# A change to a kernel

A Trainium2 kernel in raw Bass. Each change is traced through the code before it is run; then its result is given, and at the end why.

## The inputs

From the reference program:

~~~python
D_MODEL = 1024
BATCH = 1
SEQ = 256
DEPTH = 2
N_MIXERS = 2
N_GLA_LAYERS = (DEPTH + 1) // 2
N_SB_LAYERS = DEPTH // 2
D_FF = 2816
EPS = 1e-6
GLA_HEADS = 4
GLA_DK = D_MODEL // 2
GLA_DV = D_MODEL
GLA_HK = GLA_DK // GLA_HEADS
GLA_HV = GLA_DV // GLA_HEADS
GLA_GATE_RANK = 16
GLA_GATE_TAU = 16.0
GLA_CHUNK = 64
GLA_IN_COLS = GLA_DK + GLA_DK + GLA_DV + GLA_DV + GLA_GATE_RANK
SB_HEADS = 16
SB_HD = D_MODEL // SB_HEADS
SB_QBLOCK = 128
SB_IN_COLS = 3 * D_MODEL
DEPTH_2 = 1
D_MIX = D_MODEL
D_CONV = D_MIX // 2
D_ATTN = D_MIX - D_CONV
CONV_WIDTH = 3
CONV_GROUPS = 8
HEAD_DIM = 64
V_DIM = 2 * HEAD_DIM
N_HEADS = D_ATTN // V_DIM
Q_WIDTH = N_HEADS * 2 * HEAD_DIM
D_IN = 3 * D_CONV + 2 * Q_WIDTH + N_HEADS * V_DIM
Q_BLOCK = 128
N_EXPERT_GROUPS = 4
EXPERTS_PER_GROUP = 8
TOP_K = 2
D_EXPERT = D_MODEL // 2
_drawn_inputs = setup_inputs
def setup_inputs(seed=0):
    out = dict(first_inputs(seed))
    for name, value in second_inputs(seed + 1).items():
        if name != "x":
            out[name + "_2"] = value
    return out
def setup_inputs(seed=0):
    import zlib
    import numpy as np
    out = dict(_drawn_inputs(seed))
    spreads = {}
    factors = {'conv_out_g_2': 12.511,
     'q_norm_g_2': 4.094,
     'k_norm_g_2': 4.936,
     'lambda_k2_2': 3.907,
     'attn_subln_g_2': 13.408,
     'lambda_q1_2': 2.948,
     'ffn_norm_g_2': 5.352}
    for name, (base, spread) in spreads.items():
        noise = np.random.default_rng([zlib.crc32(name.encode()), seed]).standard_normal(out[name].shape)
        drawn = base * np.exp(spread * noise) if base else spread * noise
        out[name] = __import__('jax').numpy.asarray(drawn.astype(out[name].dtype))
    for name, factor in factors.items():
        out[name] = (out[name] * factor).astype(out[name].dtype)
    return out
~~~

## The kernel

This version passes the check below. Parts that the changes do not touch are left out, as marked.

~~~python
from contextlib import ExitStack
import numpy as np
import concourse.bass as bass
from concourse import mybir
F32 = mybir.dt.float32
F32R = mybir.dt.float32r
I32 = mybir.dt.int32
U32 = mybir.dt.uint32
ALU = mybir.AluOpType
ACT = mybir.ActivationFunctionType
AX = mybir.AxisListType.X
P = 128
# ... lines 13 to 45 left out
SLOTS = 32
TILES = P // SLOTS
MAX_OVER = 2 * TOKENS // (SLOTS + 1)
BASE_BATCHES = EXPERTS // TILES
MAX_BATCHES = -(-(EXPERTS + MAX_OVER) // TILES)
ITEMS = MAX_BATCHES * TILES
# ... lines 52 to 61 left out
def build(nc, t, out):
    ctx = ExitStack()
    with ctx:
# ... lines 65 to 119 left out
        psum = ctx.enter_context(nc.psum_tensor("psum", [P, 8, BANK], F32))
# ... lines 121 to 129 left out
        both_landed = [sem(f"both_landed{i}") for i in range(TILES)]
# ... lines 131 to 151 left out
        block_summed, block_normed, block_silu, block_act, block_high = (
            sem("block_" + n) for n in ("summed", "normed", "silu", "act", "high"))
        in_first, in_copied = sem("in_first"), [sem("in_copied0"), sem("in_copied1")]
        g = {n: sem("gla_" + n) for n in ("rank", "rank_sb", "rankT", "rankT_sb", "z", "z_read", "ln", "qT", "kT", "q_sb",
                                          "k_sb", "diff", "decay", "scaled", "scores", "kept", "cross", "out", "sq", "silu", "summed", "roots", "rows",
# ... lines 157 to 160 left out
        e = {n: sem("moe_" + n) for n in ("logits", "gexp_in", "gexp", "picked", "ranks", "slots", "plan", "tables",
                                          "pick_parts", "picks", "x_turned", "x_sb", "gate_up", "silu", "act", "a_turned",
                                          "a_sb", "y_sb", "shares_turned", "shares_sb", "half_scattered", "scattered",
# ... lines 164 to 223 left out
        def ffn_loads(sp, i, after_first=lambda: None):
# ... lines 225 to 230 left out
            with sp.Fori(0, N_CHUNKS - 1) as c:
# ... lines 232 to 468 left out
        def ffn_pe(pe, i, k, k_next):
# ... lines 470 to 510 left out
            with pe.Fori(0, N_CHUNKS - 3) as c:
# ... lines 512 to 548 left out
        def ffn_act(act, i, k, k_next, aside=lambda: None):
            b, done, a_done = FIRST_PIECE[f"ffn{i}"], N_CHUNKS * i, AS * i
            def inner(number):
                act.wait_ge(a_turned, number)
                act.activation(flat(aT_high), FIRST_TURN, ACT.Copy).then_inc(a_high, 1)
# ... lines 554 to 567 left out
            inner(3 * i + 1)
            round_piece(act, b + 4)
            with act.Fori(0, N_CHUNKS - 3) as c:
# ... lines 571 to 597 left out
        def ffn_dve(dve, step, i, k, k_next, early=lambda: None, aside=lambda: None):
            b, done, a_done = FIRST_PIECE[f"ffn{i}"], N_CHUNKS * i, AS * i
            def inner(number):
                dve.wait_ge(a_high, number)
                dve.tensor_tensor(flat(aT_low), FIRST_TURN, flat(aT_high).bitcast(F32), ALU.subtract).then_inc(a_low, 1)
# ... lines 603 to 637 left out
            inner(3 * i + 1)
# ... lines 639 to 642 left out
            with dve.Fori(0, N_CHUNKS - 3) as c:
# ... lines 644 to 903 left out
        def gla_act(act, step):
# ... lines 905 to 976 left out
            for tt in range(TT):
                v = proj[:, tt, 2048:2560]
                act.activation(v, v, ACT.Silu).then_inc(g["silu"], 1)
# ... lines 980 to 996 left out
        def gla_dve(dve, step):
# ... lines 998 to 1113 left out
            for tt in range(TT):
                dve.wait_ge(g["silu"], tt + 1)
# ... lines 1116 to 1292 left out
                dve.scalar_tensor_tensor(v, unit_z(u), 0.0, v, ALU.max, ALU.add).then_inc(s["sp"], 1)
# ... lines 1294 to 1344 left out
        def both(off, n):
            return proj[:, :, off:off + n]
# ... lines 1347 to 1438 left out
        def mix_act(act, step):
# ... lines 1440 to 1447 left out
            def qk_root(i):
# ... lines 1449 to 1452 left out
                act.activation(by_tile(square[:, :]), both(QK + i * D_CONV, D_CONV), ACT.Square).then_inc(m["sq"], 1)
# ... lines 1454 to 1476 left out
            def conv_root_act():
                act.wait_ge(m["conv"], 1)
                act.activation(both(XC, D_CONV), both(CG, D_CONV), ACT.Square).then_inc(m["sq"], 1)
# ... lines 1480 to 1531 left out
        def mix_dve(dve, step):
# ... lines 1533 to 1542 left out
            def qk_norm(i):
# ... lines 1544 to 1548 left out
                v = both(QK + i * D_CONV, D_CONV).rearrange("p a (b n) -> p a b n", n=DA_HD)
# ... lines 1550 to 1581 left out
            acc = both(CG, D_CONV)
            def conv_unshifted():
                dve.wait_ge(m["u"], 1)
                dve.tensor_tensor(acc, both(XC, D_CONV), weight(2), ALU.mult)
            def conv():
# ... lines 1587 to 1594 left out
                dve.tensor_tensor(acc, acc, both(BG, D_CONV), ALU.mult).then_inc(m["conv"], 1)
            def conv_norm():
# ... lines 1597 to 1601 left out
                dve.tensor_reduce(conv_sum, both(XC, D_CONV).rearrange("p a (b n) -> p a b n", n=D_CONV // 8), AX,
# ... lines 1603 to 1632 left out
            dve.tensor_tensor(both(XC, D_CONV), both(XC, D_CONV), both(CG, D_CONV), ALU.mult).then_inc(m["u"], 1)
# ... lines 1634 to 1651 left out
                dve.wait_ge(m["root"], tt + 4)
                step(dve.reciprocal(out_stat(tt, "inverse"), out_stat(tt, "root")))
                for hd in range(DA_HEADS):
                    c = slice(hd * DA_V, (hd + 1) * DA_V)
                    ins = dve.scalar_tensor_tensor(h[:, tt, D_CONV + hd * DA_V:D_CONV + (hd + 1) * DA_V],
                                                   banks(ATTN_BANK[tt])[:, c], out_stat(tt, "inverse")[:, hd:hd + 1], sub_gain,
                                                   ALU.mult, ALU.mult)
                ins.then_inc(h_ready, 1)
            piece(14)
            for tt in range(TT):
                low_half(tt, 1, tt + 3)
            out_dve(dve, "mix_out", 8)
        def mix_pool(pool, step):
            pool.wait_ge(x_half, half_no(5, 1, 1) + 1)
            pool.memset(shifted[0][0:1, 0:D_CONV], 0.0)
            pool.memset(shifted[1][0:2, 0:D_CONV], 0.0).then_inc(m["cleared"], 1)
            loads = [(conv_w, t["conv_w_2"][0].rearrange("k n -> (k n)")), (conv_gain, t["conv_out_g_2"][0]),
                     (sub_gain, t["attn_subln_g_2"][0])]
            loads += [(lam_in[:, 64 * i:64 * i + 64], t[f"lambda_{n}_2"][0]) for i, n in enumerate(("q1", "q2", "k1", "k2"))]
            for dst, src in loads:
                pool.dma_start(dst, src.partition_broadcast(P)).then_inc(mix_loaded, 16)
            for dst, src in ((q_gain, t["q_norm_g_2"]), (k_gain, t["k_norm_g_2"])):
                for c in range(2):
                    pool.dma_start(dst[DA_HD * c:DA_HD * (c + 1), :], src.rearrange("a p -> p a"),
                                   allow_slow_non_contiguous=True).then_inc(mix_loaded, 16)
        def mix_conv_pool(pool, step):
            pool.wait_ge(m["u"], 1)
            for rows in (slice(0, EVEN_ROWS), slice(EVEN_ROWS, P)):
                for i in range(2):
                    n = i + 1
                    stop = min(rows.stop, P - n)
                    pool.dma_start(by_tile(shifted[i])[rows.start + n:stop + n, :, :],
                                   both(XC, D_CONV)[rows.start:stop, :, :]).then_inc(m["shifted"], 16)
            for i in range(2):
                n = i + 1
                for r in range(n):
                    pool.dma_start(shifted[i][r:r + 1, D_CONV:2 * D_CONV],
                                   proj[P - n + r:P - n + r + 1, 0, XC:XC + D_CONV]).then_inc(m["shifted"], 16)
        pa = route_tables[:, :]
        taken = [0]
        def take(n, dt=F32):
            taken[0] += n
            assert taken[0] <= 2 * KD * TOKENS
            v = pa[:, taken[0] - n:taken[0]]
            return v if dt is F32 else v.bitcast(dt)
        early = levels[:, :, :].rearrange("p a n -> p (a n)")
        iota, group_pad = early[:, 0:P], early[:, P:P + TT * 8]
        group_top, group_at = take(TT * 8), take(TT * 8, U32)
        group, group_other = take(TT), take(TT * GROUPS)
        group_exp, group_gate = take(TT * GROUPS), take(TT)
        mine = take(TT * EXPERTS)
        top, top_at, pick = take(TT * 8), take(TT * 8, U32), take(TT * 2)
        gap, gap_exp, share = take(TT), take(TT), take(2 * TT)
        takes, takes_any = take(2 * TT * EXPERTS), take(TT * EXPERTS)
        counts, tiles_of = take(3 * EXPERTS), take(3 * EXPERTS)
        count, rank = counts[:, 0:EXPERTS], counts[:, EXPERTS:]
        over, tile_no = tiles_of[:, 0:EXPERTS], tiles_of[:, EXPERTS:]
        over_to, over_from, tile_base = take(EXPERTS), take(EXPERTS), take(EXPERTS)
        place_in, item = take(TT * EXPERTS), take(TT * EXPERTS)
        chosen = take(2 * TT * EXPERTS)
        item_of, place_of = take(2 * TT), take(2 * TT)
        from_slot, first_slot, too_far = take(2 * TT), take(2 * TT), take(2 * TT)
        over_expert, over_test = take(MAX_OVER * EXPERTS), take(MAX_OVER * EXPERTS)
        batch_over = take(4)
        plan_f, plan = take(1 + ITEMS), take(1 + ITEMS, I32)
        hots, weighed = take(2 * TT * P), early[:, 3 * P:7 * P]
        picks, shares = take(TT * P), take(TT * TILES * P)
        batch_x = gain[:, 0, :].rearrange("p (k n) -> p k n", n=P)
        spread = gain[:, 1, :].rearrange("p (j n) -> p j n", j=TILES)
        item_gate = [square[:, i * P:(i + 1) * P] for i in range(2)]
        item_act = [square[:, (2 + i) * P:(3 + i) * P] for i in range(2)]
        item_y = [square[:, 4 * P + i * 2 * P:4 * P + (i + 1) * 2 * P] for i in range(2)]
        item_aT = early[:, 2 * P:3 * P]
        ROUTE, RANKS = banks(0), banks(6)[:, 0:3 * EXPERTS]
        CNT = TT * (GROUPS + EXPERTS)
        experts = [t[f"w_exp_{n}_2"].rearrange("o g e k n -> (o g e) k n") for n in ("gate", "up", "down")]
        BATCH_X = [banks(0), banks(1)]
        SPREAD = banks(0)
        ITEM_Y = banks(1)[:, 0:2 * P]
        SUM_Y = [banks(2, 2), banks(4, 2)]
# ... lines 1732 to 1738 stand in the diff
            dve.wait_ge(e["tables"], 1)
            step(dve.memset(group_pad, -3e38))
            dve.wait_ge(e["logits"], 1)
            n = GROUPS + EXPERTS
            lg = ROUTE[:, 0:CNT].rearrange("p (a n) -> p a n", a=TT)
            step(dve.tensor_copy(by_tile(group_pad)[:, :, 0:GROUPS], lg[:, :, 0:GROUPS]))
            for tt in range(TT):
                c = slice(8 * tt, 8 * tt + 8)
                step(dve.max(group_top[:, c], group_pad[:, c]))
                ins = dve.max_index(group_at[:, c], group_top[:, c], group_pad[:, c])
            step(ins)
            highest = by_tile(group_top)[:, :, 0:1]
            step(dve.tensor_copy(group, by_tile(group_at)[:, :, 0]))
            for tt in range(TT):
                ins = dve.tensor_scalar(group_other[:, GROUPS * tt:GROUPS * (tt + 1)], iota[:, 0:GROUPS], group[:, tt:tt + 1],
                                        NEG, ALU.not_equal, ALU.mult)
            step(ins)
            for tt in range(TT):
                other = group_other[:, GROUPS * tt:GROUPS * (tt + 1)].rearrange("p (g o) -> p g o", o=1)
                ins = dve.tensor_tensor(mine[:, EXPERTS * tt:EXPERTS * (tt + 1)].rearrange("p (g e) -> p g e", g=GROUPS),
                                        lg[:, tt, GROUPS:].rearrange("p (g e) -> p g e", g=GROUPS),
                                        other.to_broadcast([P, GROUPS, PER_GROUP]), ALU.add)
            step(ins)
            for tt in range(TT):
                c = slice(8 * tt, 8 * tt + 8)
                v = mine[:, EXPERTS * tt:EXPERTS * (tt + 1)]
                step(dve.max(top[:, c], v))
                ins = dve.max_index(top_at[:, c], top[:, c], v)
            step(ins)
            step(dve.tensor_copy(pick.rearrange("p (k a) -> p a k", k=2), by_tile(top_at)[:, :, 0:2]))
            def of_choices(v, n):
                return v.rearrange("p (q o) -> p q o", o=1).to_broadcast([P, 2 * TT, n])
            def for_choices(v, n):
                return v.rearrange("p (o n) -> p o n", o=1).to_broadcast([P, 2 * TT, n])
            step(dve.tensor_tensor(takes.rearrange("p (q n) -> p q n", n=EXPERTS), for_choices(iota[:, 0:EXPERTS], EXPERTS),
                                   of_choices(pick, EXPERTS), ALU.is_equal))
            half = TT * EXPERTS
            dve.tensor_tensor(takes_any, takes[:, 0:half], takes[:, half:], ALU.add).then_inc(e["picked"], 1)
            dve.tensor_tensor(by_tile(group_exp), by_tile(group_pad)[:, :, 0:GROUPS],
                              highest.to_broadcast([P, TT, GROUPS]), ALU.subtract).then_inc(e["gexp_in"], 1)
            dve.tensor_tensor(gap, by_tile(top)[:, :, 1], by_tile(top)[:, :, 0], ALU.subtract).then_inc(e["gexp_in"], 1)
            dve.tensor_scalar(first_slot, pick, float(SLOTS), None, ALU.mult)
            rstd_dve(dve, 8)
            gained_x(dve, 1)
            dve.memset(plan_f, 0.0)
            def shares_of_choices():
                dve.wait_ge(e["gexp"], 2)
                step(dve.tensor_reduce(group_gate, by_tile(group_exp), AX, ALU.add))
                dve.reciprocal(group_gate, group_gate)
                step(dve.tensor_scalar(share[:, 0:TT], gap_exp, 1.0, None, ALU.add))
                step(dve.reciprocal(share[:, 0:TT], share[:, 0:TT]))
                step(dve.tensor_tensor(share[:, 0:TT], share[:, 0:TT], group_gate, ALU.mult))
                step(dve.tensor_tensor(share[:, 0:TT], share[:, 0:TT], rms[:, :], ALU.mult))
                step(dve.tensor_tensor(share[:, TT:], share[:, 0:TT], gap_exp, ALU.mult))
            dve.wait_ge(e["ranks"], 1)
            def at_choice(table, to):
                step(dve.tensor_tensor(chosen.rearrange("p (k n) -> p k n", k=2), takes.rearrange("p (k n) -> p k n", k=2),
                                       table.rearrange("p (o n) -> p o n", o=1).to_broadcast([P, 2, half]), ALU.mult))
                step(dve.tensor_reduce(to, chosen.rearrange("p (q n) -> p q n", n=EXPERTS), AX, ALU.add))
            at_choice(RANKS[:, EXPERTS:], place_of)
            dve.tensor_tensor(first_slot, first_slot, place_of, ALU.add)
            step(dve.tensor_scalar(too_far, place_of, SLOTS - 0.5, float(P * SLOTS), ALU.is_gt, ALU.mult))
            step(dve.tensor_tensor(from_slot, first_slot, too_far, ALU.add))
            have_rstd(dve, 8)
            picks_of(dve, 0, shares_of_choices)
            dve.tensor_copy(counts, RANKS).then_inc(e["counted"], 1)
            dve.wait_ge(e["counted"], 1)
            step(dve.tensor_scalar(count, count, -1.0, None, ALU.add))
            step(dve.tensor_scalar(tiles_of, counts, 1.0 / SLOTS, (1.0 - SLOTS) / (2 * SLOTS), ALU.mult, ALU.add))
            step(dve.tensor_scalar(tiles_of, tiles_of, TO_NEAREST, TO_NEAREST, ALU.add, ALU.subtract))
            step(dve.tensor_scalar(over, over, 0.0, None, ALU.max))
            step(dve.tensor_tensor_scan(over_to, ones[:, 0:EXPERTS], over, 0.0, ALU.mult, ALU.add))
            step(dve.tensor_tensor(over_from, over_to, over, ALU.subtract))
            dve.scalar_tensor_tensor(place_in, tile_no, -float(SLOTS), rank, ALU.mult, ALU.add)
            step(dve.tensor_tensor(tile_base, over_from, iota[:, 0:EXPERTS], ALU.subtract))
            step(dve.tensor_scalar(tile_base, tile_base, EXPERTS - 1.0, None, ALU.add))
            def per_tile(v):
                return v.rearrange("p (o n) -> p o n", o=1).to_broadcast([P, TT, EXPERTS])
            step(dve.tensor_tensor(by_tile(item), by_tile(tile_no), per_tile(tile_base), ALU.add))
            step(dve.scalar_tensor_tensor(item, tile_no, 0.0, item, ALU.is_gt, ALU.mult))
# ... lines 1819 to 1836 left out
            for i in range(extra):
                ins = dve.tensor_scalar(batch_over[:, i:i + 1], over_to[:, EXPERTS - 1:EXPERTS], TILES * i + 0.5, None, ALU.is_gt)
# ... lines 1839 to 1842 left out
        def picks_of(dve, i, between=lambda: None):
# ... lines 1844 to 1863 left out
            def for_quarters(v):
                return v.rearrange("p (j o n) -> p j o n", o=1, n=SLOTS).to_broadcast([P, TT * TILES, TILES, SLOTS])
            dve.tensor_tensor(shares.rearrange("p (j q n) -> p j q n", q=TILES, n=SLOTS), for_quarters(weighed[:, 0:TT * P]),
# ... lines 1867 to 1871 left out
            n = GROUPS + EXPERTS
            def products(half, tt):
                for k in range(4 * half, 4 * half + 4):
                    ins = pe.matmul(ROUTE[:, tt * n:(tt + 1) * n], hT_plain[:, k, tt * P:(tt + 1) * P], router[:, k, :],
                                    start=tt == 0 and k == 0, stop=False, skip_group_check=True)
                if half == 1 and tt == 0:
                    hold_clock(pe, 4)
                elif half == 1:
                    ins.then_inc(e["logits"], 1)
            first_products(pe, 8, products)
            for tt in range(TT):
                for c in range(2):
                    wait_x(pe, 8, tt, c)
                    pe.matmul(SUM_Y[tt][:, c * BANK:(c + 1) * BANK], ident[:, :], x[:, tt, c * BANK:(c + 1) * BANK],
                              start=True, stop=False, skip_group_check=True)
            pe.wait_ge(e["picked"], 1)
            a = [takes_any[:, tt * EXPERTS:(tt + 1) * EXPERTS] for tt in range(TT)]
            for c, terms in enumerate((((ones[:, 0:P], a[0]), (ones[:, 0:P], a[1])), ((strict[:, :], a[0]),),
                                       ((ones[:, 0:P], a[0]), (strict[:, :], a[1])))):
                for i, (lhs, rhs) in enumerate(terms):
                    ins = pe.matmul(RANKS[:, c * EXPERTS:(c + 1) * EXPERTS], lhs, rhs, start=c == 0 and i == 0,
                                    stop=i == len(terms) - 1, skip_group_check=True)
            ins.then_inc(e["ranks"], 1)
        def last_batch(eng):
            eng.wait_ge(e["plan"], 1)
            return eng.value_load(plan[0:1, 0:1], min_val=BASE_BATCHES - 1, max_val=MAX_BATCHES - 1)
        def at(b, per, k):
            return b * per + k if isinstance(b, int) else b[0] * per + (b[1] * per + k)
        def earlier(b):
            return b - 1 if isinstance(b, int) else (b[0], b[1] - 1)
        def later(b):
            return b + 1 if isinstance(b, int) else (b[0], b[1] + 1)
        def both_slots(j):
            return extra_pairs[:, :, :] if j == 0 else pair_ring[:, 6 - 2 * j:8 - 2 * j, :]
        def down_slot(j):
            return pair_ring[:, 6, :] if j % 2 else early_pair[:, :]
        def load(sp, to, which, expert, landed_on):
            sp.dma_start(to, experts[which][expert].rearrange("(p k) n -> p (k n)", p=P)).then_inc(landed_on, 16)
        def gate_load(sp, j, expert):
            load(sp, both_slots(j)[:, 1, :], 0, expert, both_landed[j])
        def up_load(sp, j, expert):
            load(sp, both_slots(j)[:, 0, :], 1, expert, both_landed[j])
        def down_load(sp, j, expert):
            if j < TILES - 1:
                load(sp, down_slot(j), 2, expert, down_landed[j % 2])
            else:
                rows = experts[2][expert].rearrange("(p k) n -> p (k n)", p=P)
                for i, landed_on in enumerate((down_landed[1], down_rest)):
                    half = slice(i * SLOT, (i + 1) * SLOT)
                    sp.dma_start(down_slot(j)[:, half], rows[:, half]).then_inc(landed_on, 16)
        def moe_sp(sp):
            sp.wait_ge(h_ready, H_AT["mix"] + 1)
            up_load(sp, 0, 0)
            down_load(sp, 1, 1)
            sp.wait_ge(h_ready, H_AT["n8"])
            gate_load(sp, 0, 0)
            gate_load(sp, 1, 1)
            sp.wait_ge(split, MOE)
            up_load(sp, 1, 1)
            gate_load(sp, 2, 2)
            sp.wait_ge(used, MOE)
            up_load(sp, 2, 2)
            gate_load(sp, 3, 3)
            up_load(sp, 3, 3)
            def freed(b, event):
                sp.wait_ge(pair_used, at(b, EVENTS, event))
            def expert_of(b, j):
                if isinstance(b, int):
                    return b * TILES + j
                return sp.value_load(plan[0:1, bass.ds(at(b, TILES, 1 + j), 1)], min_val=0, max_val=EXPERTS - 1)
            def both(j, b):
                expert = expert_of(later(b), j)
                freed(b, BOTH_AT[j])
                gate_load(sp, j, expert)
                up_load(sp, j, expert)
            def own_down(j, b):
                expert = expert_of(b, j)
                freed(b, DOWN_AT[j - 2])
                down_load(sp, j, expert)
            def next_down(j, b):
# ... lines 1952 to 1970 stand in the diff
            pool.wait_ge(x_half, half_no(8, 1, 1) + 1)
            pool.iota(iota, pattern=[[1, P]], base=0, channel_multiplier=0,
                      allow_small_or_imprecise_dtypes=True).then_inc(e["tables"], 1)
        def moe_pe(pe):
            route_pe(pe)
            def turn_half(half, b):
                if half == 0:
                    pe.wait_ge(e["picks"], at(b, 1, 1))
                for k in range(4):
                    kk = 4 * half + k
                    for tt in range(TT):
                        ins = pe.matmul(BATCH_X[half][:, k * P:(k + 1) * P], h[:, tt, kk * P:(kk + 1) * P],
                                        picks[:, tt * P:(tt + 1) * P], start=tt == 0, stop=tt == TT - 1,
                                        skip_group_check=True)
                ins.then_inc(e["x_turned"], 1)
            def spread_shares(i, b):
                if i == 0:
                    pe.wait_ge(e["shares"], at(b, 1, 1))
                else:
                    pe.wait_ge(e["shares_sb"], at(b, 2, 1))
                for j in (2 * i, 2 * i + 1):
                    for tt in range(TT):
                        to = SPREAD[:, (j % 2) * TOKENS + tt * P:(j % 2) * TOKENS + (tt + 1) * P]
                        ins = pe.matmul(to, shares[:, (tt * TILES + j) * P:(tt * TILES + j + 1) * P], ident[:, :], start=True,
                                        stop=True, skip_group_check=True)
                ins.then_inc(e["shares_turned"], 1)
            def gate_up(j, b):
                pe.wait_ge(both_landed[j], at(b, 32, 32))
                w = both_slots(j).rearrange("p w (k n) -> p w k n", k=KD)
                for half in range(2):
                    if j == 0:
                        pe.wait_ge(e["x_sb"], at(b, 2, half + 1))
                    for k in range(4):
                        kk = 4 * half + k
                        for c in range(TILES):
                            out_rows = ITEM_BANK[j % 2][c * SLOTS:(c + 1) * SLOTS, 0:2 * P].rearrange("p (w n) -> p w n", w=2)
                            ins = pe.matmul(out_rows, batch_x[:, kk, j * SLOTS:(j + 1) * SLOTS],
                                            w[:, :, kk, c * P:(c + 1) * P], start=kk == 0, stop=kk == KD - 1,
                                            skip_group_check=True)
                ins.then_inc(pair_used, 1)
            def turn_inner(j, b):
                inner = item_act[j % 2]
                pe.wait_ge(e["act"], at(b, TILES, j + 1))
                pe.transpose(ITEM_BANK[j % 2][:, 3 * P:4 * P], inner, ident[:, :])
                for c in range(TILES):
                    for r in range(TILES):
                        rows = slice(r * SLOTS, (r + 1) * SLOTS)
                        ins = pe.matmul(ITEM_BANK[j % 2][rows, 2 * P + c * SLOTS:2 * P + (c + 1) * SLOTS],
                                        inner[rows, :].rearrange("p (n c) -> p c n", c=TILES)[:, c, :], ident[rows, rows],
                                        start=True, stop=True, skip_group_check=True)
# ... lines 2021 to 2027 stand in the diff
                for c in range(TILES):
                    if j == TILES - 1 and c == TILES // 2:
                        pe.wait_ge(down_rest, at(b, 16, 16))
                    for q in range(TILES):
                        ins = pe.matmul(ITEM_Y[q * SLOTS:(q + 1) * SLOTS, :], item_aT[:, c * SLOTS:(c + 1) * SLOTS],
                                        w[:, c, q * QUARTER:(q + 1) * QUARTER], start=c == 0, stop=c == TILES - 1,
                                        skip_group_check=True)
                ins.then_inc(pair_used, 1)
            def scatter(j, b, last=False):
                def one(q, tt):
                    rows = slice(q * SLOTS, (q + 1) * SLOTS)
                    return pe.matmul(SUM_Y[tt][:, q * QUARTER:(q + 1) * QUARTER], spread[rows, j, tt * P:(tt + 1) * P],
                                     item_y[j % 2][rows, :], start=False, stop=False, skip_group_check=True)
                pe.wait_ge(e["y_sb"], at(b, TILES, j + 1))
                pe.wait_ge(e["shares_sb"], at(b, 2, j // 2 + 1))
                for q in range(TILES):
                    ins = one(q, q % 2)
                ins.then_inc(e["half_scattered"], 1)
                pe.wait_ge(e["half_scattered"], at(b, TILES, j + 1))
                for q in (1, 0, 3, 2):
                    ins = one(q, 1 - q % 2)
                ins.then_inc(e["all_scattered"] if last else e["scattered"], 1)
            def batch(b, following):
                gate_up(0, b)
                if b == 0:
                    pe.wait_ge(e["counted"], 1)
                else:
                    scatter(TILES - 1, earlier(b))
                gate_up(1, b)
                turn_inner(0, b)
                down(0, b)
                spread_shares(0, b)
# ... lines 2060 to 2076 stand in the diff
            for half in range(2):
                turn_half(half, 0)
            batch(0, 1)
            n = last_batch(pe)
            with pe.Fori(0, n) as c:
                batch((c, 1), (c, 2))
            scatter(TILES - 1, (n, 0), True)
        def moe_act(act):
            have_rstd(act, 8)
            act.wait_ge(e["gexp_in"], 1)
            for tt in range(TT):
                c = slice(GROUPS * tt, GROUPS * (tt + 1))
                ins = act.activation(group_exp[:, c], group_exp[:, c], ACT.Exp, scale=rstd[:, tt:tt + 1])
            ins.then_inc(e["gexp"], 1)
            act.wait_ge(e["gexp_in"], 2)
            for tt in range(TT):
                ins = act.activation(gap_exp[:, tt:tt + 1], gap[:, tt:tt + 1], ACT.Exp, scale=rstd[:, tt:tt + 1])
            ins.then_inc(e["gexp"], 1)
            def rows(half, b):
                act.wait_ge(e["x_turned"], at(b, 2, half + 1))
                act.activation(batch_x[:, 4 * half:4 * half + 4, :], BATCH_X[half].rearrange("p (k n) -> p k n", n=P),
                               ACT.Copy).then_inc(e["x_sb"], 1)
            def silu(j, b):
                act.wait_ge(pair_used, at(b, EVENTS, BOTH_AT[j]))
                act.activation(item_gate[j % 2], ITEM_BANK[j % 2][:, P:2 * P], ACT.Silu).then_inc(e["silu"], 1)
            def result(j, b):
                act.wait_ge(pair_used, at(b, EVENTS, DOWN_AT[j]))
                if b != 0 or j >= 2:
                    act.wait_ge(e["scattered"], at(b, TILES, j - 1))
# ... lines 2106 to 2118 stand in the diff
            act.activation(stat[:, 60:61], eps[:, :], ACT.Silu)
            batch(0, 1)
            n = last_batch(act)
            with act.Fori(0, n) as c:
                batch((c, 1), (c, 2))
            act.wait_ge(e["all_scattered"], 1)
            for c in range(2):
                act.activation(x[:, 0, c * BANK:(c + 1) * BANK], SUM_Y[0][:, c * BANK:(c + 1) * BANK],
                               ACT.Copy).then_inc(e["copied_act"], 1)
        def moe_dve(dve, step):
            def inner(j, b):
                dve.wait_ge(e["silu"], at(b, TILES, j + 1))
                dve.tensor_tensor(item_act[j % 2], item_gate[j % 2], ITEM_BANK[j % 2][:, 0:P], ALU.mult).then_inc(e["act"], 1)
            def inner_turned(j, b):
                dve.wait_ge(e["a_turned"], at(b, TILES, j + 1))
                dve.tensor_copy(item_aT, ITEM_BANK[j % 2][:, 2 * P:3 * P]).then_inc(e["a_sb"], 1)
            def spread_in(i, b):
                dve.wait_ge(e["shares_turned"], at(b, 2, i + 1))
                if b != 0:
                    dve.wait_ge(e["scattered"], at(b, TILES, 2 * i - 2))
                dve.tensor_copy(spread[:, 2 * i:2 * i + 2, :], SPREAD.rearrange("p (j n) -> p j n", j=2)).then_inc(e["shares_sb"], 1)
            def batch(b, next_picks):
                if b != 0:
                    inner(0, b)
                inner_turned(0, b)
                inner(1, b)
                spread_in(0, b)
                inner_turned(1, b)
# ... lines 2147 to 2154 stand in the diff
            n = last_batch(dve)
            with dve.Fori(0, n) as c:
                batch((c, 1), (c, 2))
            dve.wait_ge(e["all_scattered"], 1)
            for c in range(2):
                dve.tensor_copy(x[:, 1, c * BANK:(c + 1) * BANK], SUM_Y[1][:, c * BANK:(c + 1) * BANK]).then_inc(e["copied_dve"], 1)
        block = ctx.enter_context(nc.Block())
        @block.sync
        def _(sp):
            def x_load(tt):
                sp.dma_start(x[:, tt, :], t["x"][0, tt * P:(tt + 1) * P, :]).then_inc(x_loaded[tt], 16)
            x_load(0)
            ffn_loads(sp, 0, lambda: x_load(1))
            in_loads(sp, "gla_in")
            out_loads(sp, "gla_out")
            ffn_loads(sp, 1)
            ffn_loads(sp, 2)
            in_loads(sp, "sb_in")
            out_loads(sp, "sb_out")
            ffn_loads(sp, 3)
            in_loads(sp, "mix_in")
            down_load(sp, 0, 0)
            out_loads(sp, "mix_out")
            moe_sp(sp)
            for j in range(2):
                c = slice(j * BANK, (j + 1) * BANK)
                for tt, copied in ((0, e["copied_act"]), (1, e["copied_dve"])):
                    sp.wait_ge(copied, j + 1)
                    sp.dma_start(out[0, tt * P:(tt + 1) * P, c], x[:, tt, c]).then_inc(stored_out, 16)
            sp.wait_ge(stored_out, 2 * TT * 16)
        @block.gpsimd
        def _(pool):
            n_steps = [0]
            def step(ins):
                n_steps[0] += 1
                ins.then_inc(pool_step, 1)
                pool.wait_ge(pool_step, n_steps[0])
            def select(v, op, fill, base, pattern, by_partition):
                step(nc.gpsimd.affine_select(out=v, in_=v, compare_op=op, fill=fill, base=base, pattern=pattern,
                                             channel_multiplier=by_partition))
            pool.memset(eps[:, :], EPS).then_inc(eps_set, 1)
            step(pool.memset(ident[:, :], 0.0))
            select(ident[:, :], ALU.not_equal, 1.0, 0, [[-1, P]], 1)
            pool.sem_inc(consts, 1)
            pool.wait_ge(rounded, 2)
            pool.dma_start(wgk2[:, :], t["gla_w_gk2"][0]).then_inc(small_loaded, 16)
            pool.dma_start(bgk[:, :], t["gla_b_gk"][0].rearrange("(a p) -> p a", p=P),
                           allow_slow_non_contiguous=True).then_inc(small_loaded, 16)
            pool.dma_start(gla_gain[:, :], t["gla_o_norm"][0].partition_broadcast(P)).then_inc(small_loaded, 16)
            pool.dma_start(gkw[:, :, :], t["gla_w_in"][0][:, IN_CHUNKS * BANK:].rearrange("(k p) n -> p k n", p=P)
                           ).then_inc(small_loaded, 16)
            for dst, src in ((router[:, :, 0:GROUPS], t["w_router_group_2"]), (router[:, :, GROUPS:], t["w_router_expert_2"])):
                pool.dma_start(dst, src[0].rearrange("(k p) n -> p k n", p=P)).then_inc(small_loaded, 16)
            pool.memset(ones[:, :], 1.0)
            pool.memset(suffix[:, :], -1.0)
            pool.memset(strict[:, :], 1.0)
            pool.memset(levels[:, :, :], 0.0)
            step(pool.memset(causal[:, :], 0.0))
            select(suffix[:, :], ALU.is_ge, 0.0, 0, [[-1, P]], 1)
            select(strict[:, :], ALU.is_gt, 0.0, 0, [[1, P]], -1)
            select(causal[:, :], ALU.is_ge, NEG, 0, [[-1, P]], 1)
            for j, B in enumerate(LEVELS):
                n = P // (2 * B)
                late = levels[:, j, :].rearrange("p (m n) -> p m n", n=2 * B)[:, :, B:2 * B]
                step(pool.memset(late, 1.0))
                select(late, ALU.is_ge, 0.0, 0, [[-2 * B, n], [0, B]], 1)
                select(late, ALU.is_ge, 0.0, B - 1, [[2 * B, n], [0, B]], -1)
            pool.memset(gscore, 0.0).then_inc(consts, 1)
            pool.wait_ge(x_half, 1)
            for i, v in enumerate((t["final_norm"], t["ffn_norm_g_2"][0])):
                pool.dma_start(gain[:, i, :], v.partition_broadcast(P)).then_inc(gain_loaded, 16)
            sb_pool(pool, step, select)
            mix_pool(pool, step)
            mix_conv_pool(pool, step)
            moe_pool(pool, step)
        @block.scalar
        def _(act):
            n_steps = [0]
            def step(ins):
                n_steps[0] += 1
# ... lines 2235 to 2334 left out
def kernel(**inputs):
# ... lines 2336 to 2340 left out
    result = run_bass_kernel_spmd(nc, [arrays], core_ids=[0])
    return result.results[0]["out"]
~~~

## The check

Each version is built for the chip and then run in the instruction-level simulator with its race detector on. The run must end, and the outputs must be finite and agree with the reference within bounds. A version can fail by a data race, a semaphore race, a deadlock, NaN or inf, wrong values, a read of memory that it has not written, or a refusal by the build. The simulator fills memory that was never written with NaN and refuses most reads of bytes that still belong to an earlier tile.

## Change 1, to the kernel above

~~~diff
--- before.py
+++ after.py
@@ -1732,7 +1732,7 @@
         ITEM_BANK = [banks(7), banks(6)]
         QUARTER = D // TILES
         EVENTS = 2 * TILES
-        BOTH_AT, DOWN_AT = [1, 2, 4, 6], [3, 5, 7, 8]
+        BOTH_AT, DOWN_AT = [1, 2, 4, 5], [3, 6, 7, 8]
         def k_of(v, k):
             return v[:, k * TT:(k + 1) * TT]
         def route_dve(dve, step, first_inner):
@@ -1952,19 +1952,25 @@
                 expert = expert_of(later(b), j)
                 freed(b, DOWN_AT[j + 2])
                 down_load(sp, j, expert)
-            def reload(b):
+            both(0, 0)
+            both(1, 0)
+            own_down(2, 0)
+            both(2, 0)
+            own_down(3, 0)
+            both(3, 0)
+            next_down(0, 0)
+            next_down(1, 0)
+            n = last_batch(sp)
+            with sp.Fori(1, n) as c:
+                b = (c, 0)
+                own_down(2, b)
+                own_down(3, b)
                 both(0, b)
                 both(1, b)
-                own_down(2, b)
+                next_down(0, b)
                 both(2, b)
-                own_down(3, b)
                 both(3, b)
-                next_down(0, b)
                 next_down(1, b)
-            reload(0)
-            n = last_batch(sp)
-            with sp.Fori(1, n) as c:
-                reload((c, 0))
             own_down(2, (n, 0))
             own_down(3, (n, 0))
         def moe_pool(pool, step):
@@ -2021,7 +2027,7 @@
                 ins.then_inc(e["a_turned"], 1)
             def down(j, b):
                 pe.wait_ge(e["a_sb"], at(b, TILES, j + 1))
-                if j == TILES - 2:
+                if j == 1:
                     pe.wait_ge(e["x_sb"], at(b, 2, 4))
                 pe.wait_ge(down_landed[j % 2], at(b, 32, 16 * (j // 2 + 1)))
                 w = down_slot(j).rearrange("p (c n) -> p c n", n=D)
@@ -2060,17 +2066,17 @@
                 gate_up(2, b)
                 scatter(0, b)
                 turn_inner(1, b)
-                down(1, b)
                 spread_shares(1, b)
                 gate_up(3, b)
-                scatter(1, b)
-                turn_inner(2, b)
                 pe.wait_ge(e["shares_sb"], at(b, 2, 2))
                 for half in range(2):
                     turn_half(half, following)
+                down(1, b)
+                turn_inner(2, b)
+                scatter(1, b)
                 down(2, b)
+                turn_inner(3, b)
                 scatter(2, b)
-                turn_inner(3, b)
                 down(3, b)
             pe.wait_ge(h_ready, H_AT["n8"] + TT)
             hold_clock(pe, 9)
@@ -2106,13 +2112,13 @@
                 act.activation(item_y[j % 2], ITEM_Y, ACT.Copy).then_inc(e["y_sb"], 1)
             def batch(b, following):
                 silu(0, b)
-                for j in (1, 2):
-                    silu(j, b)
-                    result(j - 1, b)
+                silu(1, b)
+                result(0, b)
+                silu(2, b)
                 silu(3, b)
                 for half in range(2):
                     rows(half, following)
-                for j in (2, 3):
+                for j in (1, 2, 3):
                     result(j, b)
             for half in range(2):
                 rows(half, 0)
@@ -2147,8 +2153,8 @@
                 inner(2, b)
                 spread_in(1, b)
                 picks_of(dve, next_picks)
+                inner(3, b)
                 inner_turned(2, b)
-                inner(3, b)
                 inner_turned(3, b)
             route_dve(dve, step, lambda: inner(0, 0))
             batch(0, 1)
~~~

### Trace

1. Hunks. H1: `BOTH_AT` [1,2,4,6] becomes [1,2,4,5], `DOWN_AT` [3,5,7,8] becomes [3,6,7,8] (`pair_used`). H2: SP's reloads are unrolled for batch 0; the loop issues `own_down(2)`, `own_down(3)` first and moves `next_down(0)` ahead of `both(2)` (`both_landed`, `down_landed`, `down_rest`, weight slots). H3: the `x_sb` wait moves from `down(2)` to `down(1)` (bank 1). H4: PE order; `turn_half` precedes `down(1)`, `turn_inner(3)` precedes `scatter(2)` (banks 0, 1, 6, 7). H5: ACT order; `result(1)` follows `rows`. H6: DVE swaps `inner(3)` and `inner_turned(2)`.

2. Do the constants match PE's increments of `pair_used`? New order: gate_up 0 (1), gate_up 1 (2), down 0 (3), gate_up 2 (4), gate_up 3 (5), down 1 (6), down 2 (7), down 3 (8). That is `BOTH_AT` = [1,2,4,5], `DOWN_AT` = [3,6,7,8], with `EVENTS` = 8.

3. SP thresholds. `own_down(j,b)` waits 8b+`DOWN_AT[j-2]`: 8b+3, 8b+6. `next_down(j,b)` waits 8b+7, 8b+8. `both(j,b)` waits 8b+1, 2, 4, 5. Batch 0 order: 1,2,3,4,6,5,7,8. PE reaches 6 needing only the prologue loads and down weights 0, 1, so `both(3,0)` is merely late; its data serves batch 1. Loop trip c=1: 11,14,9,10,15,12,13,16. For 11 PE needs gate_up 0,1 of batch 1 (`both(0,0)`, `both(1,0)`) and `down(0,1)` (`next_down(0,0)`), all issued earlier. For 14 it needs `both(2,0)`, `both(3,0)`, `next_down(1,0)`. For 15, `down(2,1)` waits `down_landed[0]` ≥ 64, met by `own_down(2,1)`; 16 needs `own_down(3,1)`. Both were issued first in the trip. A middle trip c repeats this with 8c. The tail `own_down(2,n)`, `own_down(3,n)` waits 8n+3, 8n+6, fed by trip n−1. No cycle passes through SP.

4. Can two loads share a count? `down_landed[0]` receives `down_load(0,0)` 16, `own_down(2,0)` 32, `next_down(0,0)` 48, `own_down(2,1)` 64. Each is issued only after the down that consumed the previous one (events 3, 7, 11), and that down waited for the full previous count. `down_landed[1]` alternates likewise at events 6, 8, 14, and `down_rest` gains 16 per batch, the next after 8b+14. The Trainium skill, DMA: Bandwidth & Descriptors, warns that two DMAs in flight on one semaphore can fill each other's count; here one is in flight at a time. `both_landed[j]` takes two DMAs and is waited at their total 32b+32. Each slot overwrite follows its reader's event: `early_pair` after down 0 or 2, `pair_ring[:, 6]` after down 1 or 3.

5. Deadlock among PE, ACT, DVE, batch b, from gate_up 2. ACT runs silu 2 (event 4). PE runs `scatter(0)` (`y_sb` 4b+1 from `result(0)`), `turn_inner(1)`, `spread_shares(1)`, gate_up 3. DVE runs `inner_turned(1)`, `inner(2)`, `spread_in(1)` (`shares_turned` 2b+2; `scattered` ≥ 4b, from `scatter(3,b−1)`), then `picks_of`. Lines 1844 to 1863 of `picks_of` are left out. PE waits `shares_sb` 2b+2 and `picks`, then runs `turn_half`; ACT runs silu 3 and `rows`; `down(1)` gets `x_sb` 2b+4 and `a_sb` 4b+2. `result(1)` waits event 6 and `scattered` 4b. `turn_inner(2)` needs `act` 4b+3 from `inner(2)`. `inner(3)` needs silu 3 only, and `inner_turned(2)` follows `turn_inner(2)`. `result(2)` needs `scattered` 4b+1, `result(3)` needs 4b+2 from `scatter(1)`. Every printed wait is met.

6. Bank 1 holds `ITEM_Y` and `BATCH_X[1]`. `turn_half(1)` overwrites it after `result(0)` read it: `scatter(0)` waited `y_sb` 4b+1 earlier on PE. `down(1)` overwrites after `rows(1)`: `at(b,2,4)` = 2b+4, and `x_sb` stands at 2 after the prologue plus 2 per batch, so the count fits. `down(2)` follows `scatter(1)` (`y_sb` 4b+2). `down(3)` follows `scatter(2)` (4b+3). `down(0,b+1)` follows `scatter(3,b)`. The `start=c == 0` per quadrant is unchanged.

7. Bank 0. `turn_half(0)` follows the wait `shares_sb` 2b+2. The next `spread_shares(0,b+1)` follows the `x_sb` wait of `down(1)`.

8. Bank 7, `ITEM_BANK[0]`. gate_up 2 follows `down(0)`, which waited `a_sb` 4b+1. `turn_inner(2)` waits `inner(2)`, which waited silu 2. gate_up(0,b+1) follows `down(2)`, whose `a_sb` 4b+3 covers `inner_turned(2)`.

9. Bank 6, `ITEM_BANK[1]`. The readers for item 1 are silu 1, `inner(1)` and `dve.tensor_copy(item_aT, ITEM_BANK[j % 2][:, 2 * P:3 * P]).then_inc(e["a_sb"], 1)` in `inner_turned(1)`. Before the change `down(1)` stood ahead of gate_up 3 and waited `a_sb` 4b+2. Now PE runs `turn_inner(1)`, `spread_shares(1)`, `gate_up(3)`. Does anything order gate_up 3's write after `inner_turned(1)`? `spread_shares(1)` waits `shares_sb` ≥ 2b+1, raised by `spread_in(0)`, and DVE's order is `inner(1)`, `spread_in(0)`, `inner_turned(1)`: that increment precedes the copy. `gate_up(3)` waits only `both_landed[3]` ≥ 32b+32, a load issued by SP in the previous batch or the prologue; its `x_sb` wait is for j == 0 only. The wait `shares_sb` 2b+2, which would cover the copy, stands after gate_up 3. In batch 0, `turn_inner(1)` raises `a_turned` to 2, releasing DVE to read bank 6 columns 256:384, while PE issues four matmuls to bank 0 and then 32 matmuls into bank 6 columns 0:256 on all four quadrants. The columns are disjoint, so no byte is shared. The Trainium skill, PSUM — Partial Sum Buffer, states that a TensorE write and a VectorE read on one bank × quadrant collide even at disjoint columns, and that PSUM is to be guarded by bank. The copy spans 128 partitions. The pair is an unordered bank conflict in every batch.

10. SBUF buffers. `item_aT`: `inner_turned(2)` waits `a_turned` 4b+3, raised on a matmul of `turn_inner(2)`, which now follows `down(1)`. The Trainium skill, TensorE: Matmul & The Clock Gate, states that matmuls complete in program order, so down 1's reads are finished. `inner_turned(3)` follows `down(2)` likewise, since `turn_inner(3)` comes after it. `batch_x`: `rows` waits `x_turned`, raised after gate_up 3. `item_act[1]`: `inner(3)` waits silu 3, which waits event 5, after `turn_inner(1)`. `item_gate[1]`: silu 3 follows event 5, after PE's wait on `act` 4b+2. `item_gate[0]`: silu 2 follows event 4, after `turn_inner(0)`'s wait. `item_y[1]`: `result(1)` waits `scattered` 4b. `spread[:, 2:4]` keeps its wait. These close on printed lines.

11. Weighing. Counts, DMA semaphores, operands and space are sound, and no wait cycle shows. One ordering was lost with the move of `down(1)`: gate_up 3's write to bank 6 against `inner_turned(1)`'s read, first met in batch 0. No semaphore chain links them on any schedule, although the bytes differ, so a byte-only view would see nothing and the values could still come out right. The forecast is a data race in the form of a PSUM bank conflict on bank 6.

Verdict before the run: it fails with a data race (chance of passing: 17 in 100).

### Result

The version failed with a data race.

~~~text
PsumBankConflict: PSUM bank conflict (core 0): DVE READ(psum) and the earlier PE WRITE(psum) both use PSUM bank 6, partitions 0-31, and nothing orders them: the earlier instruction is PE instruction #5698 and engine DVE is only synchronized with PE instructions through #5689.
Prior Instruction I-7136 :  PE Matmult out=[dt.float32@psum_set+3072:[[4096, 32], [1, 256]]] in=[dt.float32@pair_ring_49_set+512:[[28672, 128], [4096, 2], [1, 128]], dt.float32@gain_set+224:[[2048, 128], [1, 32]]] start_tensor_calc=False stop_tensor_calc=False tile_size=(128, 32) tile_position=(0, 0) 
Current Instruction I-3257 : DVE TensorCopy wait:S[moe_a_turned]>=2 out=[dt.float32@levels_set+256:[[896, 128], [1, 128]]] in=[dt.float32@psum_set+3328:[[4096, 128], [1, 128]]]  update:S[moe_a_sb]++1
~~~

## Trying a fix

Step 9 found this fault: the `TensorCopy` waiting `moe_a_turned` >= 2 is `inner_turned(1, 0)`, and the `Matmult` into `pair_ring`'s product at 3072 is `gate_up(3, 0)`, both on bank 6. PE needs `a_sb` 4b+2 before `gate_up(3, b)`; the new PE order otherwise stays.

~~~diff
--- before.py
+++ after.py
@@ -2068,4 +2068,5 @@
                 turn_inner(1, b)
                 spread_shares(1, b)
+                pe.wait_ge(e["a_sb"], at(b, TILES, 2))
                 gate_up(3, b)
                 pe.wait_ge(e["shares_sb"], at(b, 2, 2))
~~~

The wait makes the copy finish before PE writes bank 6. `inner_turned(1)` needs only `turn_inner(1)` and, through `spread_in(0)`, `spread_shares(0)`, both earlier on PE, so no cycle forms. The third `a_sb` increment of the batch needs `turn_inner(2)`, behind this wait, so the count is safe; `down(1)` merely repeats it. Banks 0, 1 and 7 and the load thresholds recount clean. What remains is a hidden fault in the left-out part of `picks_of`. Chance of passing: 88 in 100.

The patched version passed the check.

The pass confirms that the wait cures the bank 6 conflict, with no cycle; the patched version was not run on a chip. It gives up only the overlap of `gate_up(3)` with the copy; the wait could also stand before `spread_shares(1, b)`. The forecast's "needs only" is too narrow: `inner(1)` waits `e["silu"]`, and `spread_in(0)` past batch 0 waits `at(b, TILES, 2 * i - 2)` of `scattered`. Both are fed by earlier PE work.

## Why change 1 failed

The rule is the one that step 9 cites: a TensorE write and a VectorE read on one bank × quadrant collide even at disjoint columns. Before the change, `down(1, b)` stood ahead of `gate_up(3, b)`, and its `a_sb` wait protected that write too. By that rule a chip would be harmed whenever the two overlap: error status 1004, and possibly a wrong `item_aT`.

The trace in hindsight. Step 9 decided it, and it holds: it named the lost wait, the pair, the bank, the disjoint columns and batch 0. Step 5 left the body of `picks_of` open, and step 10's close on `spread[:, 2:4]` rested on a wait that the change left alone. The message settles step 11's doubt: for this PE write and DVE read in PSUM the checker judges by bank × quadrant, not by byte. The patched version adds one wait and passes, which supports steps 2 to 8 and 10 in the simulator; no second fault was named.

To carry over. When a PE stage is moved later in a reordered pipeline, list the waits inside it and check each PE write that used to follow it against the DVE and ACT reads and writes of the same PSUM bank × quadrant, disjoint columns included.
